# A change to a kernel

A Trainium2 kernel in raw Bass. Each change is traced through the code before it is run; then its result is given, and at the end why.

## The inputs

From the reference program:

~~~python
D_MODEL = 1024
BATCH = 1
SEQ = 256
DEPTH = 2
CTX_LEN = 256
GRID_W = 64
EPS = 1e-6
SSM_WIDTH = 512
SSM_GROUP = 16
SSM_GROUPS = SSM_WIDTH // SSM_GROUP
SSM_STATE = 64
DT_MIN = 0.001
DT_MAX = 0.1
RET_WIDTH = 512
RET_HEADS = 4
RET_HEAD_DIM = RET_WIDTH // RET_HEADS
RET_CHUNK = 128
ROPE_BASE = 10000.0
PEER_HEADS = 8
PEER_NKEYS = 128
PEER_EXPERTS = PEER_NKEYS * PEER_NKEYS
PEER_DKEY = 128
PEER_TOPK = 16
PEER_BLOCK = 128
IN_COLS = SSM_WIDTH + 4 * RET_WIDTH + 2 * D_MODEL
IN_SPLITS = (SSM_WIDTH, SSM_WIDTH + RET_WIDTH, SSM_WIDTH + 2 * RET_WIDTH,
             SSM_WIDTH + 3 * RET_WIDTH, SSM_WIDTH + 4 * RET_WIDTH,
             SSM_WIDTH + 4 * RET_WIDTH + D_MODEL)
kernel_name = "hybrid_s5_retention_peer_diffusion_trunk"
~~~

The reference program's inputs, by name, type and shape:

~~~text
x: float32 [1, 256, 1024]
c: float32 [1, 1024]
ctx: float32 [1, 256, 1024]
c_ctx: float32 [1024]
w_mod: float32 [2, 1024, 6144]
b_mod: float32 [2, 6144]
norm1_g: float32 [2, 1024]
norm2_g: float32 [2, 1024]
w_in: float32 [2, 1024, 4608]
ssm_B_re: float32 [2, 32, 64, 16]
ssm_B_im: float32 [2, 32, 64, 16]
ssm_C_re: float32 [2, 32, 16, 64]
ssm_C_im: float32 [2, 32, 16, 64]
ssm_D: float32 [2, 512]
ssm_lam_re_f: float32 [2, 32, 64]
ssm_lam_im_f: float32 [2, 32, 64]
ssm_log_dt_f: float32 [2, 32]
ssm_lam_re_b: float32 [2, 32, 64]
ssm_lam_im_b: float32 [2, 32, 64]
ssm_log_dt_b: float32 [2, 32]
w_ssm_glu: float32 [2, 512, 2048]
ret_decay_f: float32 [2, 4]
ret_decay_b: float32 [2, 4]
w_ret_up: float32 [2, 512, 1024]
w_out: float32 [2, 1024, 1024]
peer_w_q: float32 [2, 1024, 1024]
peer_sub_keys: float32 [2, 8, 2, 128, 64]
peer_u: float32 [2, 16384, 1024]
peer_v: float32 [2, 16384, 1024]
final_norm_g: float32 [1024]
~~~

## The kernel

This version passes the check below. Parts that the changes do not touch are left out, as marked.

~~~python
import math
from contextlib import ExitStack
import concourse.bass as bass
import numpy as np
from concourse import mybir
P = 128
DM = 1024
KD = DM // P
CTX, SEQ = 256, 256
TL = CTX + SEQ
DEPTH = 2
SSM = 512
# ... lines 13 to 15 left out
GRID_W = 64
EPS = 1e-6
NH, NK, TOPK = 8, 128, 16
CANDS = TOPK + (TOPK - 1) * TOPK // 2
HALF = 64
RING = 4
SLOT = 2048
MOD_UNITS = 24
# ... lines 24 to 26 left out
MERGE_UNITS, OUT_UNITS, WQ_UNITS = 8, 4, 4
# ... lines 28 to 37 left out
C_N = 693
# ... lines 39 to 50 left out
LANES = DEPTH * NG
B_FRE, B_FIM, B_BRE, B_BIM, B_RE, B_IM, B_CRE, B_CIM = range(8)
STAGES = [("mod", 0, 0)]
for _l in range(DEPTH):
# ... lines 55 to 74 stand in the diff
        out[st] = base
        base += units_of(st)
    return out
BASE = first_units()
# ... lines 79 to 93 stand in the diff
    return [s for s in STAGES if s[0] in ("norm1", "norm2", "final")].index(st)
class Chain:
    def __init__(self, eng, sem):
        self.eng, self.sem, self.n, self.extra = eng, sem, 0, None
    def value(self):
        return self.n if self.extra is None else self.extra + self.n
    def link(self, ins):
        self.mark(ins)
        self.eng.wait_ge(self.sem, self.value())
# ... lines 103 to 105 left out
    def loop(self, i, per):
        self.start, self.per, self.extra = self.n, per, i * per
    def end(self, turns):
        assert self.n - self.start == self.per, (self.n - self.start, self.per)
        self.n, self.extra = self.start + turns * self.per, None
def build_program(nc, a, until=None):
    stages = STAGES if until is None else STAGES[:until]
    ctx = ExitStack()
    with ctx:
        def sb(name, shape, dt=F32, on=ctx):
            return on.enter_context(nc.sbuf_tensor(name, shape, dt))
        def sem(name):
            return ctx.enter_context(nc.semaphore(name))
        lend = ExitStack()
        xT = sb("xT", [P, KD, TL], on=lend)
        lend.close()
        lend = ExitStack()
        hot = sb("hot", [P, 4, 2, 4, P], on=lend)
        lend.close()
        ehi = sb("ehi", [P, 4, DM], F32R)
        cst = sb("cst", [P, C_N])
# ... lines 127 to 129 left out
        modT = sb("modT", [P, DEPTH, 6, KD, 2])
# ... lines 131 to 135 left out
        zeros = sb("zeros", [P, P])
# ... lines 137 to 188 left out
        first = ExitStack()
# ... lines 190 to 192 left out
        first = ExitStack()
# ... lines 194 to 197 left out
        wlB = sb("wlB", [P, 2, 256], F32R, on=first)
        first.close()
        sb("first_space", [P, KD * 2 * 384 + 3 * 384], on=peer)
        over = ExitStack()
        gateB = sb("gateB", [P, NK, 256], on=over)
        over.close()
        h2n = sb("h2n", [P, DM], on=peer)
# ... lines 205 to 210 stand in the diff
        ga = sb("ga", [P, NK], on=over)
# ... lines 212 to 218 stand in the diff
        rs2 = sb("rs2", [P, 256], on=over)
        h2T = sb("h2T", [P, KD, 256], on=over)
        mrow1 = sb("mrow1", [P, 6 * DM], on=over)
        qrT = sb("qrT", [P, NH, 256], on=over)
        keys = sb("keys", [P, NH, 256], on=over)
        sc = sb("sc", [P, 2, NH * 2, NK], on=over)
        sc2 = sb("sc2", [P, 4, NK], on=over)
# ... lines 226 to 240 left out
        over = ExitStack()
        yout = sb("yout", [P, 3, DM], on=over)
        over.close()
        over = ExitStack()
# ... lines 245 to 247 left out
        ps = ctx.enter_context(nc.psum_tensor("ps", [P, 8, 512], F32))
# ... lines 249 to 253 left out
        x_low_back, x_half_back, x_back = sem("x_low_back"), sem("x_half_back"), sem("x_back")
# ... lines 255 to 276 left out
        gates_on, sg_ready, m_ready, x_ready = sem("gates_on"), sem("sg_ready"), sem("m_ready"), sem("x_ready")
# ... lines 278 to 281 left out
        hot_ready, gate_ps, gate_ready = sem("hot_ready"), sem("gate_ps"), sem("gate_ready")
        uhi_ready, ulo_ready, vhi_ready, vlo_ready = sem("uhi_ready"), sem("ulo_ready"), sem("vhi_ready"), sem("vlo_ready")
        a_ready, act_ready, w_ready, y_ready, y_col = (
# ... lines 285 to 290 stand in the diff
        ident = cst[:, C_ID:C_ID + P]
        iota = cst[:, C_IOTA:C_IOTA + P]
        eps = cst[:, C_EPS:C_EPS + 1]
# ... lines 294 to 297 left out
        def arrived(eng, u, i=None, per=0):
            n = 16 * (u // RING + 1)
            eng.wait_ge(unit_in[u % RING], n if i is None else i * (16 * per // RING) + n)
        def unit_used(eng, u, i=None, per=0):
            n = u // RING + 1
            eng.wait_ge(used[u % RING], n if i is None else i * (per // RING) + n)
# ... lines 304 to 306 left out
        def count(eng, s, n):
            eng.wait_ge(s, n + CREDIT[s.name])
# ... lines 309 to 314 left out
        def gather_arrived(eng, slot, i):
            eng.wait_ge(gather_in[slot % 2], i * 32 + 16 * (slot // 2 + 1))
        block = ctx.enter_context(nc.Block())
        @block.sync
        def _(sp):
            sp.dma_start(cst[:, :], a["consts"]).then_inc(const_in, 16)
            sp.dma_start(par[:, :], a["params"]).then_inc(const_in, 16)
            sp.dma_start(xT[:, :, :], a["x_t"]).then_inc(const_in, 16)
            def load(u, src, i=None, per=0):
                n = u // RING
                if i is None:
                    if n >= 1:
                        sp.wait_ge(used[u % RING], n)
                else:
                    sp.wait_ge(used[u % RING], i * (per // RING) + n)
                w = src.shape[-1]
                sp.dma_start(ring[:, u % RING, 0:w], src).then_inc(unit_in[u % RING], 16)
            def stream(u, src, count):
                head = RING if u < RING else 0
                for k in range(head):
                    load(u + k, src[k])
                turns_ = (count - head) // RING
                with sp.Fori(0, turns_) as i:
                    for k in range(RING):
                        load(u + head + k, src[bass.ds(i * RING + (head + k), 1)].rearrange("o p n -> (o p) n"), i, RING)
            for st in stages:
# ... lines 341 to 344 left out
                elif kind == "front":
                    for k in range(FRONT_UNITS):
                        load(u + k, a["w_front"][l, k])
                    sp.wait_ge(h_ready, KD * (norms_before(("norm1", l, 0)) + 1))
                    sp.dma_start(mcst[:, :], a["mixer_consts"]).then_inc(mcst_in, 16)
                elif kind == "s5":
                    def taps(i):
                        n = 4 * l + i
                        sp.wait_ge(kbar_ready, n + 1)
                        scratch = a["k_scratch"][n]
                        sp.dma_start(scratch, kbar[:, :, :]).then_inc(k_out, 16)
                        sp.wait_ge(k_out, 16 * (n + 1))
                        for b in range(T8):
                            src = scratch.rearrange("(j r) g x -> r g j x", j=4)[0:16, :, :, 16 * b:16 * b + P]
                            dst = mk[16 * b:16 * b + 16, :, :].rearrange("p (g j) x -> p g j x", g=2)
                            sp.dma_start(dst, src).then_inc(m_in, 16)
# ... lines 361 to 374 left out
                elif kind == "merge":
                    stream(u, a["w_merge"][l], MERGE_UNITS)
                    stream(u + MERGE_UNITS, a["w_out"][l], OUT_UNITS)
                elif kind == "route":
                    stream(u, a["w_q"][l], WQ_UNITS)
                    if h == 1:
                        sp.wait_ge(h_ready, KD * (norms_before(("norm2", l, h)) + 1))
                        sp.dma_start(keys[:, :, :], a["keys"][l]).then_inc(keys_in, 16)
# ... lines 383 to 391 stand in the diff
                    sp.wait_ge(stored, 16)
        @block.gpsimd
        def _(pool):
            for st in stages:
                kind, l, h = st
                if kind == "route":
                    p = passes_before(st)
                    if p + 1 == routes_by(l):
                        pool.wait_ge(h_ready, KD * (norms_before(("norm2", l, h)) + 1))
                        pool.dma_start(a["x_scratch"], xT[:, :, :]).then_inc(x_held, 16)
                    for tb in range(2):
                        pool.wait_ge(eq_ready, 2 * p + tb + 1)
                        e4 = eq[:, tb, 0, :, :].rearrange("p (h k) a -> p h k a", h=NH)
                        t4 = topf[:, tb, 0::2, :].unsqueeze(2).to_broadcast([P, NH, TOPK, TOPK])
                        pool.tensor_tensor(e4, e4, t4, ALU.mult).then_inc(eq_times, 1)
                elif kind == "experts":
# ... lines 408 to 427 stand in the diff
            def mm(out, w, x, start, stop, **k):
                return pe.matmul(out, w, x, start=start, stop=stop, **k)
            def norm_mean(st, sqb, w):
                n = norms_before(st)
                for k in range(KD):
                    pe.wait_ge(sq_ready, KD * n + k + 1)
                    last = mm(ps[:, 7, 0:w], cst[:, C_ONES_D:C_ONES_D + P], sqb[:, k, :], k == 0, k == KD - 1)
# ... lines 435 to 453 left out
            for st in stages:
# ... lines 455 to 489 left out
                elif kind == "s5":
                    lo, hi = layer_width(l)
                    w_ = hi - lo
# ... lines 493 to 634 left out
                elif kind == "merge":
                    lo, hi = layer_width(l)
                    w_ = hi - lo
                    pe.wait_ge(ys_ready, 4 * (l + 1))
                    pe.wait_ge(yr_ready, l + 1)
                    for j in range(MERGE_UNITS):
# ... lines 641 to 644 left out
                        for part in range(3):
                            src = gT if part == 2 else uT
# ... lines 647 to 651 left out
                    for j in range(OUT_UNITS):
                        v = u + MERGE_UNITS + j
                        arrived(pe, v)
                        if j >= 2:
                            pe.wait_ge(x_ready, X_COUNT[st] + j - 1)
# ... lines 657 to 662 left out
                elif kind == "route":
                    p = passes_before(st)
                    def queries(k):
                        arrived(pe, u + k)
                        if k >= 2:
                            pe.wait_ge(qr_ready, WQ_UNITS * p + k - 1)
# ... lines 669 to 676 left out
                    def scores(k):
                        pe.wait_ge(qr_ready, WQ_UNITS * p + k + 1)
                        if k >= 2:
                            pe.wait_ge(score_ready, WQ_UNITS * p + k - 1)
# ... lines 681 to 691 left out
                    pe.wait_ge(score_ready, WQ_UNITS * (p + 1))
# ... lines 693 to 698 left out
                    for tb in range(2 if h else 1):
                        for k in range(3):
                            last = pe.transpose(ps[:, tb, k * P:(k + 1) * P], pick[:, tb, k, :], ident)
                    if not h:
                        for c in range(KD):
# ... lines 704 to 727 stand in the diff
                        hi, lo_ = ehi[:, k % 2, :], elo[:, v % RING, 0:DM]
                        for c in range(KD):
                            s_ = slice(c * P, (c + 1) * P)
                            if l:
                                mm(ps[:, 4 + k % 4, :], hi[:, s_], h2[:, c, :, :].rearrange("p s t -> p (s t)"), c == 0, False)
                                last = mm(ps[:, 4 + k % 4, 0:256], lo_[:, s_], h2[:, c, 0, :], False, c == KD - 1)
                            else:
                                o = ps[:, 6 + k % 2, 0:384]
                                mm(o, hi[:, s_], h2[:, c, 0, :], c == 0, False)
                                mm(o, hi[:, s_], h2[:, c, 1, :], False, False)
                                last = mm(o, lo_[:, s_], h2[:, c, 0, :], False, c == KD - 1)
                        last.then_inc(a_ready, 1)
                    def down(k, i):
                        v = u + k
                        pe.wait_ge(vlo_ready, i * RING + (ub + k + 1))
                        count(pe, w_ready, i * RING + (ub + k + 1))
                        hi, lo_ = ehi[:, 2 + k % 2, :], elo[:, v % RING, DM:2 * DM]
                        for tb in range(tiles):
                            t_ = slice(tb * P, (tb + 1) * P)
                            for w_, val in ((wh, hi), (wh, lo_), (wl, hi)):
                                for n in range(2):
                                    last = mm(ps[:, 2 * tb + n, :], w_[:, k % 2, t_], val[:, n * 512:(n + 1) * 512],
# ... lines 750 to 781 stand in the diff
            act.wait_ge(const_in, 48)
            def squares(st, sqb, lo, w):
                for k in range(KD):
                    act.activation(sqb[:, k, :], xT[:, k, lo:lo + w], ACT.Square).then_inc(sq_ready, 1)
# ... lines 786 to 789 left out
            def shifted(st, dst, w, lo, row):
                n = norms_before(st)
                for k in range(KD):
                    act.wait_ge(h_scaled, KD * n + k + 1)
                    for hf in range(w // 256):
                        side = hf if w > 256 else lo // CTX
# ... lines 796 to 802 left out
            def mod_rows(u, row, first, n, bank):
                with act.Fori(0, n // RING) as i:
                    for k in range(RING):
                        unit_used(act, u + k, i, RING)
                        act.activation(row[:, bass.ds(i * (256 * RING) + 256 * (first + k), 256)],
                                       ps[:, bank + k, 0:256], ACT.Copy).then_inc(mod_row, 1)
            for st in stages:
                kind, l, h = st
                u = BASE[st]
                if kind == "mod":
# ... lines 813 to 821 left out
                    act.activation(sp_(S_COS), sp_(S_T2), ACT.Sin, scale=-1.0,
                                   bias=cst[:, C_HPI:C_HPI + 1]).then_inc(s5_trig, 1)
                    stddev(("norm1", 0, 0), rs1, TL)
                    mod_rows(u, mrow0, 0, MOD_UNITS, 0)
                elif kind == "norm1":
                    if l:
                        act.wait_ge(x_ready, X_COUNT[st])
                        act.wait_ge(x_back, 16 * passes_done(st))
# ... lines 830 to 832 left out
                elif kind == "norm2" or kind == "final":
                    act.wait_ge(x_ready, X_COUNT[st])
                    if passes_done(st):
                        act.wait_ge(x_back, 16 * passes_done(st))
# ... lines 837 to 840 left out
                elif kind == "front":
# ... lines 842 to 847 left out
                    for k in range(FRONT_UNITS):
                        unit_used(act, u + k)
                        b = 2 * (k % 2)
                        if k < 4:
                            src = ps[:, b:b + 2, :].rearrange("p b (t c) -> p (b t) c", c=256)
                            if k < 2:
                                dst = unat[:, 16 * k:16 * k + 16, :, :].rearrange("p g r c -> p r g c")
                                src = src.rearrange("p r (g c) -> p r g c", c=16)
                            else:
                                dst = vN[:, :, (k - 2) * 256:(k - 1) * 256]
                        else:
                            dst, src = kT[:, 2 * k - 8:2 * k - 6, :], ps[:, b:b + 2, :]
                        act.activation(dst, src, ACT.Copy).then_inc(proj_out, 1)
                elif kind == "s5":
                    lo, hi = layer_width(l)
                    w_ = hi - lo
# ... lines 864 to 912 left out
                    for i in range(S5_ITER):
                        ahead = i + 1 < S5_ITER
# ... lines 915 to 929 left out
                elif kind == "ret":
# ... lines 931 to 939 left out
                    for hd in range(RH):
                        act.wait_ge(o_ps, l * RH + hd + 1)
                        act.activation(oT[:, hd, lo:hi], ps[:, 6 + hd % 2, lo:hi], ACT.Copy).then_inc(o_copied, 1)
# ... lines 943 to 948 left out
                elif kind == "merge":
                    lo, hi = layer_width(l)
                    w_ = hi - lo
                    act.wait_ge(yr_ready, l + 1)
                    for j in range(MERGE_UNITS):
# ... lines 954 to 956 left out
                        act.activation(sgb[:, j % 2, 0:w_], ps[:, 2 + j % 2, 0:w_], ACT.Sigmoid).then_inc(sg_ready, 1)
                elif kind == "route":
                    p = passes_before(st)
                    def scores_out(k):
                        act.wait_ge(score_out, WQ_UNITS * p + k + 1)
                        b = 2 + 2 * (k % 2)
                        act.activation(sc[:, :, 4 * k:4 * k + 4, :].rearrange("p t a n -> p t (a n)"), ps[:, b:b + 2, :],
                                       ACT.Copy).then_inc(score_ready, 1)
                    for k in range(WQ_UNITS):
                        unit_used(act, u + k)
                        act.activation(qrT[:, 2 * k:2 * k + 2, :],
                                       ps[:, k % 2, :].rearrange("p (a b) -> p a b", a=2), ACT.Copy).then_inc(qr_ready, 1)
# ... lines 969 to 978 left out
                    idxT = peer_tiles(l)[1]
                    if h:
                        act.activation(idxT[:, :, 0:256].rearrange("p k (b t) -> p b k t", b=2),
                                       ps[:, 0:2, 0:3 * P].rearrange("p b (k t) -> p b k t", k=3), ACT.Copy
                                       ).then_inc(pick_col, 1)
                    else:
                        act.activation(h2n[:, :], ps[:, 4:6, :].rearrange("p b d -> p (b d)"), ACT.Copy)
# ... lines 986 to 1015 stand in the diff
                        if k >= 2 or not isinstance(i, int):
                            act.wait_ge(a_ready, i * RING + (ub + k - 1))
                        act.activation(ehi[:, k % 2, :], ring[:, (u + k) % RING, 0:DM], ACT.Copy).then_inc(uhi_ready, 1)
# ... lines 1019 to 1028 stand in the diff
                        unit_used(act, u + k - 2, i, RING)
                        act.activation(ehi[:, 2 + k % 2, :], ring[:, (u + k) % RING, DM:2 * DM], ACT.Copy
                                       ).then_inc(vhi_ready, 1)
                        if not l:
                            gathered(k, i)
                        act.wait_ge(a_ready, i * RING + (ub + k + 1))
                        count(act, w_ready, i * RING + (ub + k - 1))
                        if l:
                            act.activation(actT[:, k % 2, :], ps[:, 4 + k % 4, 0:256], ACT.Copy).then_inc(a_copied, 1)
                            act.wait_ge(sum_ready, i * RING + (k + 1))
                            act.activation(actT[:, k % 2, :], actT[:, k % 2, :], ACT.Gelu).then_inc(act_ready, 1)
                        else:
# ... lines 1041 to 1057 stand in the diff
            link = own.link
            v = nc.vector
            dve.wait_ge(const_in, 48)
            for s_ in (mod_row, gate_ready, gate_ps, w_ready):
                dve.sem_inc(s_, CREDIT[s_.name])
# ... lines 1063 to 1065 left out
            def normed(st, rs, w, dst, lo, gains, done):
                if st != ("norm1", 0, 0):
                    inverted(st, rs, w)
                for k in range(KD):
                    for hf in range(w // 256):
                        side = hf if w > 256 else lo // CTX
                        s_ = slice(hf * 256, hf * 256 + 256)
# ... lines 1073 to 1089 left out
            for st in stages:
# ... lines 1091 to 1142 left out
                elif kind == "front":
# ... lines 1144 to 1147 left out
                    turns = scr[:, 2:4, :].rearrange("p a b -> p (a b)")[:, 0:NG * 17].rearrange("p (a b) -> p a b", b=17).bitcast(I32)
# ... lines 1149 to 1323 left out
                elif kind == "merge":
# ... lines 1325 to 1333 left out
                    for j in range(OUT_UNITS):
                        unit_used(dve, u + MERGE_UNITS + j)
                        for t in range(2):
                            for side in range(lo // CTX, 2):
                                k = 2 * j + t
                                xs = xT[:, k, CTX * side:CTX * side + 256]
# ... lines 1340 to 1343 left out
                elif kind == "route":
# ... lines 1345 to 1418 left out
                    if not h:
                        dve.wait_ge(pick_ready, p + 1)
                        v.tensor_copy(gval[:, :], pick[:, 1, 2, :])
                        link(v.scalar_tensor_tensor(place[:, 0:P], pick[:, 1, 0, :], float(NK), pick[:, 1, 1, :],
                                                    ALU.mult, ALU.add))
                        v.tensor_copy(gidx[:, :], place[:, 0:P]).then_inc(gidx_ready, 1)
                    half = next_mod(st)
# ... lines 1426 to 1478 stand in the diff
                        r = (u + k) % RING
                        v.tensor_tensor(elo[:, r, DM:2 * DM], ring[:, r, DM:2 * DM], ehi[:, 2 + b, :].bitcast(F32),
                                        ALU.subtract).then_inc(vlo_ready, 1)
                        if l:
                            dve.wait_ge(a_copied, i * RING + (k + 1))
                            v.tensor_tensor(actT[:, b, :], actT[:, b, :], ps[:, 4 + k % 4, 256:512], ALU.add
                                            ).then_inc(sum_ready, 1)
                        else:
# ... lines 1487 to 1519 stand in the diff
    c[:, C_ONES_D:C_ONES_D + P] = 1.0 / DM
    c[:, C_ONES_H:C_ONES_H + P] = 1.0 / P
    c[:, C_IOTA:C_IOTA + P] = np.arange(P)
# ... lines 1523 to 1543 left out
    for d in range(P):
        at = (t // GRID_W if d < 64 else t % GRID_W).astype(np.float32) * freqs[d % 32]
# ... lines 1546 to 1551 left out
def layouts(i):
# ... lines 1553 to 1556 left out
    def tiles(w, per, n=P):
# ... lines 1558 to 1565 left out
    glu, up = f("w_ssm_glu"), f("w_ret_up")
# ... lines 1567 to 1606 left out
def kernel(**inputs):
    import concourse.bacc as bacc
    from concourse.bass_utils import run_bass_kernel_spmd
    nc = bacc.Bacc("TRN2", target_bir_lowering=False, num_devices=1, dynamic_dma_scratch_size=8192)
    arrays = layouts(inputs)
# ... lines 1612 to 1617 stand in the diff
    got = r.results[0]["out_t"]
    return np.ascontiguousarray(got.transpose(1, 0, 2).reshape(DM, SEQ).T)[None]
~~~

## The check

Each version is built for the chip and then run in the instruction-level simulator with its race detector on. The run must end, and the outputs must be finite and agree with the reference within bounds. A version can fail by a data race, a semaphore race, a deadlock, NaN or inf, wrong values, a read of memory that it has not written, or a refusal by the build. The simulator fills memory that was never written with NaN and refuses most reads of bytes that still belong to an earlier tile.

## Change 1, to the kernel above

~~~diff
--- before.py
+++ after.py
@@ -55,20 +55,15 @@
     STAGES += [("norm1", _l, 0), ("front", _l, 0), ("s5", _l, 0), ("ret", _l, 0), ("merge", _l, 0)]
     for _h in ((1, 0) if _l < DEPTH - 1 else (1,)):
         STAGES += [("norm2", _l, _h), ("route", _l, _h)]
-    for _s in range(2 if _l < DEPTH - 1 else 1):
-        STAGES += [("gates", _l, _s), ("experts", _l, _s)]
+    STAGES += [("gates", _l, 0), ("experts", _l, 0)]
 STAGES += [("final", 0, 1)]
 def next_mod(stage):
     return {("route", 0, 1): 0, ("route", 0, 0): 1}.get(stage)
 def dense_tokens(l):
     return 384 if l < DEPTH - 1 else 256
-def sweep_units(l):
-    return NK // 2 if l < DEPTH - 1 else NK
-def closes(stage):
-    return stage[0] == "experts" and (stage[1] == DEPTH - 1 or stage[2] == 1)
 def units_of(stage):
     return {"mod": MOD_UNITS, "front": FRONT_UNITS, "s5": 4 * S5_ITER, "ret": DIST_UNIT,
-            "merge": MERGE_UNITS + OUT_UNITS, "route": WQ_UNITS + MOD_UNITS // 2 * (next_mod(stage) is not None), "experts": sweep_units(stage[1])}.get(stage[0], 0)
+            "merge": MERGE_UNITS + OUT_UNITS, "route": WQ_UNITS + MOD_UNITS // 2 * (next_mod(stage) is not None), "experts": NK}.get(stage[0], 0)
 def first_units():
     base, out = 0, {}
     for st in STAGES:
@@ -79,15 +74,18 @@
 X_COUNT, _n = {}, 0
 for _st in STAGES:
     X_COUNT[_st] = _n
-    _n += OUT_UNITS if _st[0] == "merge" else closes(_st)
+    _n += OUT_UNITS if _st[0] == "merge" else _st[0] == "experts"
 def passes_before(st):
     return [s for s in STAGES if s[0] == "norm2"].index(("norm2", st[1], st[2]))
 def passes_done(st):
-    return sum(closes(s) for s in STAGES[:STAGES.index(st)])
+    return sum(s[0] == "experts" for s in STAGES[:STAGES.index(st)])
 def units_before(st):
-    return sum(sweep_units(s[1]) for s in STAGES[:STAGES.index(st)] if s[0] == "experts")
+    return NK * passes_done(st)
 def groups_before(st):
     return sum(dense_tokens(s[1]) // 4 for s in STAGES[:STAGES.index(st)] if s[0] == "gates")
+NEAR, BACK = NK // 2, 16
+def spills_before(st):
+    return sum(dense_tokens(s[1]) // 8 for s in STAGES[:STAGES.index(st)] if s[0] == "gates" and s[1] < DEPTH - 1)
 def routes_by(l):
     return 2 if l < DEPTH - 1 else 3
 def norms_before(st):
@@ -205,6 +203,9 @@
         gidx = sb("gidx", [P, NK], U32, on=peer)
         gval = sb("gval", [P, NK], on=peer)
         over = ExitStack()
+        spill = sb("spill", [P, 2, NK - NEAR, 8], on=over)
+        over.close()
+        over = ExitStack()
         actA = sb("actA", [P, 2, 384], on=over)
         whA = sb("whA", [P, 2, 384], F32R, on=over)
         wlA = sb("wlA", [P, 2, 384], F32R, on=over)
@@ -212,7 +213,7 @@
         gw = sb("gw", [P, NK], on=over)
         gbuf = sb("gbuf", [P, 2, 2 * DM], on=over)
         yg = sb("yg", [P, DM], on=over)
-        gateA = sb("gateA", [P, NK // 2, 384], on=over)
+        gateA = sb("gateA", [P, 384 // 8, NEAR, 8], on=over)
         over.close()
         over = ExitStack()
         sq2 = sb("sq2", [P, KD, 256], on=over)
@@ -285,6 +286,8 @@
             sem("a_ready"), sem("act_ready"), sem("w_ready"), sem("y_ready"), sem("y_col"))
         gidx_ready, dot_ready, gw_ready, acc_done = sem("gidx_ready"), sem("dot_ready"), sem("gw_ready"), sem("acc_done")
         acc_zero = sem("acc_zero")
+        gate_back = sem("gate_back")
+        spill_out = [sem(f"spill_out{b}") for b in range(2)]
         gather_in = [sem(f"gather_in{b}") for b in range(2)]
         y_copied, a_copied, sum_ready = sem("y_copied"), sem("a_copied"), sem("sum_ready")
         fin_ready = sem("fin_ready")
@@ -383,9 +386,32 @@
                     half = next_mod(st)
                     if half is not None:
                         stream(u + WQ_UNITS, a["w_mod"][l + 1, MOD_UNITS // 2 * half:MOD_UNITS // 2 * (half + 1)], MOD_UNITS // 2)
+                elif kind == "gates" and l < DEPTH - 1:
+                    gb, e = groups_before(st), BASE[("experts", l, 0)]
+                    for k in range(RING):
+                        load(e + k, a["experts"][l, k])
+                    with sp.Fori(0, dense_tokens(l) // 16) as i:
+                        for b in range(2):
+                            count(sp, gate_ready, i * 4 + (gb + 2 * b + 2))
+                            sp.dma_start(a["gate_scratch"][bass.ds(i * 2 + b, 1)].rearrange("o p n t -> (o p) n t"),
+                                         spill[:, b, :, :]).then_inc(spill_out[b], 16)
+                elif kind == "experts" and l < DEPTH - 1:
+                    back = a["gate_scratch"].rearrange("m p n t -> p m n t")
+                    def turns(first, n):
+                        with sp.Fori(0, n) as i:
+                            for k in range(RING):
+                                load(u + first + k, a["experts"][l, bass.ds(i * RING + (first + k), 1)].rearrange(
+                                    "o p n -> (o p) n"), i, RING)
+                    for b in range(NEAR // BACK):
+                        turns(RING + BACK * b, BACK // RING)
+                        s_ = slice(BACK * b, BACK * (b + 1))
+                        for parity in range(2):
+                            sp.wait_ge(spill_out[parity], 8 * spills_before(st))
+                        count(sp, w_ready, units_before(st) + BACK * (b + 1))
+                        sp.dma_start(gateA[:, :, s_, :], back[:, :, s_, :]).then_inc(gate_back, 16)
+                    turns(RING + NEAR, (NK - NEAR) // RING - 1)
                 elif kind == "experts":
-                    n = sweep_units(l)
-                    stream(u, a["experts"][l, n * h:n * (h + 1)], n)
+                    stream(u, a["experts"][l], NK)
                 elif kind == "final":
                     sp.wait_ge(fin_ready, KD)
                     sp.dma_start(a["out"], fout[:, :, :]).then_inc(stored, 16)
@@ -408,20 +434,19 @@
                     if l < DEPTH - 1:
                         pool.wait_ge(gidx_ready, 1)
                         pool.wait_ge(pick_col, 2)
-                        for k in range(NK // 2 * h, NK // 2 * (h + 1)):
+                        for k in range(NK):
                             if k >= 2:
                                 pool.wait_ge(acc_done, k - 1)
                             pool.indirect_dma_start(gbuf[:, k % 2, :], None, a["expert_rows"],
                                                     bass.IndirectOffsetOnAxis(gidx[:, k:k + 1], 0)
                                                     ).then_inc(gather_in[k % 2], 16)
-                    if closes(st):
-                        lo_, up_ = slice(0, KD // 2), slice(KD // 2, KD)
-                        mine, other = slice(CTX, TL), slice(0, CTX)
-                        pool.wait_ge(a_ready, units_before(st) + sweep_units(l))
-                        pool.dma_start(xT[:, lo_, :], a["x_scratch"][:, lo_, :]).then_inc(x_low_back, 16)
-                        pool.wait_ge(y_ready, l + 1)
-                        pool.dma_start(xT[:, up_, mine], a["x_scratch"][:, up_, mine]).then_inc(x_half_back, 16)
-                        pool.dma_start(xT[:, up_, other], a["x_scratch"][:, up_, other]).then_inc(x_back, 16)
+                    lo_, up_ = slice(0, KD // 2), slice(KD // 2, KD)
+                    mine, other = slice(CTX, TL), slice(0, CTX)
+                    pool.wait_ge(a_ready, units_before(st) + NK)
+                    pool.dma_start(xT[:, lo_, :], a["x_scratch"][:, lo_, :]).then_inc(x_low_back, 16)
+                    pool.wait_ge(y_ready, l + 1)
+                    pool.dma_start(xT[:, up_, mine], a["x_scratch"][:, up_, mine]).then_inc(x_half_back, 16)
+                    pool.dma_start(xT[:, up_, other], a["x_scratch"][:, up_, other]).then_inc(x_back, 16)
         @block.tensor
         def _(pe):
             pe.wait_ge(const_in, 48)
@@ -704,24 +729,22 @@
                             last = pe.transpose(ps[:, 4 + c // 4, (c % 4) * P:(c % 4) * P + P], h2T[:, c, P:2 * P], ident)
                     last.then_inc(pick_ps, 1)
                 elif kind == "gates":
-                    gb, nj = groups_before(st), sweep_units(l)
+                    gb = groups_before(st)
                     with pe.Fori(0, dense_tokens(l) // 16) as i:
                         for g in range(4):
                             count(pe, gate_ready, i * 4 + (gb + g - 3))
                             pe.wait_ge(hot_ready, i * 4 + (gb + g + 1))
                             pe.wait_ge(hot_times, i * 4 + (gb + g + 1))
-                            o = ps[:, 4 + g, :] if l else ps[:, 6 + g // 2, (g % 2) * 256:(g % 2) * 256 + 256]
                             for t in range(4):
-                                last = mm(o[:, t * nj:(t + 1) * nj], hot[:, g, 0, t, :], hot[:, g, 1, t, 0:nj], True, True)
+                                last = mm(ps[:, 4 + g, t * P:(t + 1) * P], hot[:, g, 0, t, :], hot[:, g, 1, t, :], True, True)
                             last.then_inc(gate_ps, 1)
                 elif kind == "experts":
-                    ub, nu, tiles = units_before(st), sweep_units(l), dense_tokens(l) // P
+                    ub, tiles = units_before(st), dense_tokens(l) // P
                     h2, _, _, _, wh, wl = peer_tiles(l)
                     count(pe, gate_ready, groups_before(st))
                     pe.wait_ge(pick_col, routes_by(l))
-                    if h == 0:
-                        for b in range(2 * tiles):
-                            mm(ps[:, b, :], zeros[:, :], cst[:, 0:512], True, False)
+                    for b in range(2 * tiles):
+                        mm(ps[:, b, :], zeros[:, :], cst[:, 0:512], True, False)
                     def up(k, i):
                         v = u + k
                         pe.wait_ge(ulo_ready, i * RING + (ub + k + 1))
@@ -750,32 +773,31 @@
                                               False, False)
                         last.then_inc(used[v % RING], 1)
                     up(0, 0)
-                    with pe.Fori(0, nu // RING - 1) as i:
+                    with pe.Fori(0, NK // RING - 1) as i:
                         for k in range(RING):
                             up(k + 1, i)
                             down(k, i)
                     for k in range(RING):
                         if k < RING - 1:
-                            up(k + 1, nu // RING - 1)
-                        down(k, nu // RING - 1)
-                    if closes(st):
-                        for b in range(2 * tiles):
-                            last = mm(ps[:, b, :], zeros[:, :], cst[:, 0:512], False, True)
-                        last.then_inc(y_ready, 1)
-                        if l:
-                            for tb in range(2):
-                                pe.wait_ge(y_copied, 3 + tb + 1)
-                                for d in range(KD):
-                                    last = pe.transpose(ps[:, 4 + d // 2, (d % 2) * 256 + tb * P:(d % 2) * 256 + tb * P + P],
-                                                        yout[:, tb, d * P:(d + 1) * P], ident)
-                        else:
-                            pe.wait_ge(y_copied, 3)
-                            pe.wait_ge(acc_done, NK)
+                            up(k + 1, NK // RING - 1)
+                        down(k, NK // RING - 1)
+                    for b in range(2 * tiles):
+                        last = mm(ps[:, b, :], zeros[:, :], cst[:, 0:512], False, True)
+                    last.then_inc(y_ready, 1)
+                    if l:
+                        for tb in range(2):
+                            pe.wait_ge(y_copied, 3 + tb + 1)
                             for d in range(KD):
-                                s_ = slice(d * P, (d + 1) * P)
-                                for q, part in enumerate((yout[:, 2, s_], yg[:, s_], yout[:, 0, s_], yout[:, 1, s_])):
-                                    last = pe.transpose(ps[:, d, q * P:(q + 1) * P], part, ident)
-                        last.then_inc(y_col, 1)
+                                last = pe.transpose(ps[:, 4 + d // 2, (d % 2) * 256 + tb * P:(d % 2) * 256 + tb * P + P],
+                                                    yout[:, tb, d * P:(d + 1) * P], ident)
+                    else:
+                        pe.wait_ge(y_copied, 3)
+                        pe.wait_ge(acc_done, NK)
+                        for d in range(KD):
+                            s_ = slice(d * P, (d + 1) * P)
+                            for q, part in enumerate((yout[:, 2, s_], yg[:, s_], yout[:, 0, s_], yout[:, 1, s_])):
+                                last = pe.transpose(ps[:, d, q * P:(q + 1) * P], part, ident)
+                    last.then_inc(y_col, 1)
         @block.scalar
         def _(act):
             own = Chain(act, act_own)
@@ -986,30 +1008,34 @@
                         act.activation(idxT[:, :, 256:384], ps[:, 0, 0:3 * P].rearrange("p (k t) -> p k t", k=3), ACT.Copy
                                        ).then_inc(pick_col, 1)
                 elif kind == "gates":
-                    gb, nj, ng = groups_before(st), sweep_units(l), dense_tokens(l) // 4
+                    gb, ng = groups_before(st), dense_tokens(l) // 4
                     _, idxT, gate, _, _, _ = peer_tiles(l)
                     def columns(n):
                         count(act, gate_ps, gb + n + 2)
-                        dst = gate[:, :, 4 * n:4 * n + 8]
+                        b, m = 4 + n % 4, n // 2
+                        src = ps[:, b:b + 2, :].rearrange("p b (t n) -> p n b t", n=NK)
                         if l:
-                            b = 4 + n % 4
-                            src = ps[:, b:b + 2, :].rearrange("p b (t n) -> p n b t", n=nj)
-                            dst = dst.rearrange("p n (b t) -> p n b t", b=2)
+                            dst = gate[:, :, 4 * n:4 * n + 8].rearrange("p n (b t) -> p n b t", b=2)
+                            act.activation(dst, src, ACT.Copy).then_inc(gate_ready, 2)
                         else:
-                            src = ps[:, 6 + n // 2 % 2, :].rearrange("p (t n) -> p n t", n=nj)
-                        act.activation(dst, src, ACT.Copy).then_inc(gate_ready, 2)
+                            near, far = gate[:, m, :, :], spill[:, m % 2, :, :]
+                            act.activation(near.rearrange("p n (b t) -> p n b t", b=2), src[:, 0:NEAR, :, :], ACT.Copy)
+                            if m >= 2:
+                                act.wait_ge(spill_out[m % 2], 16 * (m // 2))
+                            act.activation(far.rearrange("p n (b t) -> p n b t", b=2), src[:, NEAR:NK, :, :], ACT.Copy
+                                           ).then_inc(gate_ready, 2)
                     for n in range(ng):
                         act.wait_ge(hot_eq, gb + n + 1)
                         for t in range(3):
                             k = 4 * n + t
-                            o = hot[:, n % 4, 1, t, 0:nj]
+                            o = hot[:, n % 4, 1, t, :]
                             last = act.activation(o, o, ACT.Copy, scale=idxT[:, 2, k:k + 1])
                         last.then_inc(hot_times, 1)
                         if n % 2 and n > 2:
                             columns(n - 3)
                     columns(ng - 2)
                 elif kind == "experts":
-                    ub, nu = units_before(st), sweep_units(l)
+                    ub = units_before(st)
                     actT = peer_tiles(l)[3]
                     def u_high(k, i):
                         arrived(act, u + k, i, RING)
@@ -1019,10 +1045,12 @@
                     act.wait_ge(x_held, 16 * (l + 1))
                     u_high(0, 0)
                     u_high(1, 0)
+                    if not l:
+                        for parity in range(2):
+                            act.wait_ge(spill_out[parity], 8 * spills_before(st))
                     def gathered(k, i):
-                        s_ = nu * h + k
-                        act.wait_ge(dot_ready, i * RING + (s_ + 1))
-                        at = slice(s_, s_ + 1) if isinstance(i, int) and i == 0 else bass.ds(i * RING + s_, 1)
+                        act.wait_ge(dot_ready, i * RING + (k + 1))
+                        at = bass.ds(i * RING + k, 1)
                         own.link(act.activation(ga[:, at], ga[:, at], ACT.Gelu))
                         act.activation(gw[:, at], ga[:, at], ACT.Copy, scale=gval[:, at]).then_inc(gw_ready, 1)
                     def step(k, i, ahead):
@@ -1041,17 +1069,16 @@
                             act.activation(actT[:, k % 2, :], ps[:, 6 + k % 2, 0:384], ACT.Gelu).then_inc(act_ready, 1)
                         if ahead:
                             u_high(k + 2, i)
-                    with act.Fori(0, nu // RING - 1) as i:
+                    with act.Fori(0, NK // RING - 1) as i:
                         own.loop(i, 0 if l else RING)
                         for k in range(RING):
                             step(k, i, True)
-                        own.end(nu // RING - 1)
+                        own.end(NK // RING - 1)
                     for k in range(RING):
-                        step(k, nu // RING - 1, k < 2)
-                    if closes(st):
-                        act.wait_ge(y_ready, l + 1)
-                        for tb in range(dense_tokens(l) // P):
-                            act.activation(yout[:, tb, :], ps[:, 2 * tb:2 * tb + 2, :], ACT.Copy).then_inc(y_copied, 1)
+                        step(k, NK // RING - 1, k < 2)
+                    act.wait_ge(y_ready, l + 1)
+                    for tb in range(dense_tokens(l) // P):
+                        act.activation(yout[:, tb, :], ps[:, 2 * tb:2 * tb + 2, :], ACT.Copy).then_inc(y_copied, 1)
         @block.vector
         def _(dve):
             own = Chain(dve, dve_own)
@@ -1426,53 +1453,48 @@
                     if half is not None:
                         mod_tables(l + 1, 3 * half, 3 * half + 3, 2)
                 elif kind == "gates":
-                    gb, nj = groups_before(st), sweep_units(l)
+                    gb = groups_before(st)
                     idxT = peer_tiles(l)[1]
                     dve.wait_ge(pick_col, routes_by(l))
                     dve.wait_ge(x_held, 16 * (l + 1))
-                    if h:
-                        unit_used(dve, u - 1)
-                    keys_ = iota[:, nj * h:nj * (h + 1)]
                     for n in range(dense_tokens(l) // 4):
                         g, k = n % 4, 4 * n + 3
                         count(dve, gate_ps, gb + n - 3)
-                        v.tensor_tensor(hot[:, g, 1, 0:3, 0:nj], keys_.unsqueeze(1).to_broadcast([P, 3, nj]),
-                                        idxT[:, 1, 4 * n:4 * n + 3].unsqueeze(2).to_broadcast([P, 3, nj]), ALU.is_equal
+                        v.tensor_tensor(hot[:, g, 1, 0:3, :], iota.unsqueeze(1).to_broadcast([P, 3, P]),
+                                        idxT[:, 1, 4 * n:4 * n + 3].unsqueeze(2).to_broadcast([P, 3, P]), ALU.is_equal
                                         ).then_inc(hot_eq, 1)
-                        v.tensor_scalar(hot[:, g, 1, 3, 0:nj], keys_, idxT[:, 1, k:k + 1], idxT[:, 2, k:k + 1],
+                        v.tensor_scalar(hot[:, g, 1, 3, :], iota, idxT[:, 1, k:k + 1], idxT[:, 2, k:k + 1],
                                         ALU.is_equal, ALU.mult)
                         v.tensor_tensor(hot[:, g, 0, :, :], iota.unsqueeze(1).to_broadcast([P, 4, P]),
                                         idxT[:, 0, 4 * n:4 * n + 4].unsqueeze(2).to_broadcast([P, 4, P]), ALU.is_equal
                                         ).then_inc(hot_ready, 1)
                 elif kind == "experts":
-                    ub, nu = units_before(st), sweep_units(l)
+                    ub = units_before(st)
                     _, _, gate, actT, wh, wl = peer_tiles(l)
                     def u_low(k, i):
                         dve.wait_ge(uhi_ready, i * RING + (ub + k + 1))
                         r = (u + k) % RING
                         v.tensor_tensor(elo[:, r, 0:DM], ring[:, r, 0:DM], ehi[:, k % 2, :].bitcast(F32), ALU.subtract
                                         ).then_inc(ulo_ready, 1)
-                    if not l and not h:
+                    if not l:
                         v.memset(yg[:, :], 0.0).then_inc(acc_zero, 1)
                     u_low(0, 0)
                     u_low(1, 0)
                     def dot(k, i):
-                        s_ = nu * h + k
-                        gather_arrived(dve, s_, i)
-                        at = slice(s_, s_ + 1) if isinstance(i, int) and i == 0 else bass.ds(i * RING + s_, 1)
+                        gather_arrived(dve, k, i)
+                        at = bass.ds(i * RING + k, 1)
                         rows = gbuf[:, k % 2, 0:DM]
                         v.scalar_tensor_tensor(rows, rows, 1.0, h2n[:, :], ALU.mult, ALU.mult, accum_out=ga[:, at]
                                                ).then_inc(dot_ready, 1)
                     def add_row(k, i):
-                        s_ = nu * h + k
-                        dve.wait_ge(gw_ready, i * RING + (s_ + 1))
+                        dve.wait_ge(gw_ready, i * RING + (k + 1))
                         dve.wait_ge(acc_zero, 1)
-                        dve.wait_ge(acc_done, i * RING + s_)
-                        at = slice(s_, s_ + 1) if isinstance(i, int) and i == 0 else bass.ds(i * RING + s_, 1)
+                        dve.wait_ge(acc_done, i * RING + k)
+                        at = bass.ds(i * RING + k, 1)
                         v.scalar_tensor_tensor(yg[:, :], gbuf[:, k % 2, DM:2 * DM], gw[:, at], yg[:, :], ALU.mult, ALU.add
                                                ).then_inc(acc_done, 1)
-                    def step(k, i, ahead):
-                        b = k % 2
+                    def step(k, i, ahead, first=0):
+                        b, k = k % 2, first + k
                         if not l:
                             dot(k, i)
                         dve.wait_ge(vhi_ready, i * RING + (ub + k + 1))
@@ -1487,33 +1509,46 @@
                             add_row(k, i)
                         dve.wait_ge(act_ready, i * RING + (ub + k + 1))
                         unit_used(dve, u + k - 2, i, RING)
-                        g = gate[:, bass.ds(i * RING + k, 1), :].rearrange("p o t -> p (o t)")
-                        link(v.tensor_tensor(actT[:, b, :], actT[:, b, :], g, ALU.mult))
+                        w_ = actT[:, b, :]
+                        if l:
+                            g = gate[:, bass.ds(i * RING + k, 1), :].rearrange("p o t -> p (o t)")
+                        else:
+                            g = gate[:, :, bass.ds(i * RING + k % NEAR, 1), :].rearrange("p m o t -> p m (o t)")
+                            w_ = w_.rearrange("p (m t) -> p m t", t=8)
+                        link(v.tensor_tensor(w_, w_, g, ALU.mult))
                         link(v.tensor_copy(wh[:, b, :], actT[:, b, :]))
                         v.tensor_tensor(wl[:, b, :], actT[:, b, :], wh[:, b, :].bitcast(F32), ALU.subtract
                                         ).then_inc(w_ready, 1)
                         if ahead:
                             u_low(k + 2, i)
-                    with dve.Fori(0, nu // RING - 1) as i:
-                        own.loop(i, 2 * RING)
-                        for k in range(RING):
-                            step(k, i, True)
-                        own.end(nu // RING - 1)
+                    def turns(first, n):
+                        with dve.Fori(0, n) as i:
+                            own.loop(i, 2 * RING)
+                            for k in range(RING):
+                                step(k, i, True, first)
+                            own.end(n)
+                    if l:
+                        turns(0, NK // RING - 1)
+                    else:
+                        turns(0, NEAR // RING)
+                        for q in range((NK - NEAR) // BACK):
+                            dve.wait_ge(gate_back, 16 * (q + 1))
+                            at_end = NEAR + BACK * (q + 1) == NK
+                            turns(NEAR + BACK * q, BACK // RING - at_end)
                     for k in range(RING):
-                        step(k, nu // RING - 1, k < 2)
-                    if closes(st):
-                        dve.wait_ge(x_low_back, 16 * (l + 1))
-                        dve.wait_ge(y_col, l + 1)
-                        for k in range(KD):
-                            if k == KD // 2:
-                                dve.wait_ge(x_half_back, 16 * (l + 1))
-                                if not l:
-                                    dve.wait_ge(x_back, 16)
-                            for side in range(l, 2):
-                                xs = xT[:, k, CTX * side:CTX * side + 256]
-                                y_ = ps[:, 4 + k // 2, (k % 2) * 256:(k % 2) * 256 + 256] if l else ps[:, k, CTX * side:CTX * side + 256]
-                                last = v.scalar_tensor_tensor(xs, y_, modT[:, l, 5, k, side:side + 1], xs, ALU.mult, ALU.add)
-                        last.then_inc(x_ready, 1)
+                        step(k, 0, k < 2, NK - RING)
+                    dve.wait_ge(x_low_back, 16 * (l + 1))
+                    dve.wait_ge(y_col, l + 1)
+                    for k in range(KD):
+                        if k == KD // 2:
+                            dve.wait_ge(x_half_back, 16 * (l + 1))
+                            if not l:
+                                dve.wait_ge(x_back, 16)
+                        for side in range(l, 2):
+                            xs = xT[:, k, CTX * side:CTX * side + 256]
+                            y_ = ps[:, 4 + k // 2, (k % 2) * 256:(k % 2) * 256 + 256] if l else ps[:, k, CTX * side:CTX * side + 256]
+                            last = v.scalar_tensor_tensor(xs, y_, modT[:, l, 5, k, side:side + 1], xs, ALU.mult, ALU.add)
+                    last.then_inc(x_ready, 1)
 def constants():
     c = np.zeros((P, C_N), np.float32)
     c[:, C_ID:C_ID + P] = np.eye(P)
@@ -1612,6 +1647,7 @@
     aps = {k: nc.dram_tensor(f"in_{k}", a.shape, F32, kind="ExternalInput").ap() for k, a in arrays.items()}
     aps["out"] = nc.dram_tensor("out_t", (P, KD, SEQ), F32, kind="ExternalOutput").ap()
     aps["x_scratch"] = nc.dram_tensor("x_scratch", (P, KD, TL), F32, kind="Internal").ap()
+    aps["gate_scratch"] = nc.dram_tensor("gate_scratch", (384 // 8, P, NK - NEAR, 8), F32, kind="Internal").ap()
     aps["k_scratch"] = nc.dram_tensor("k_scratch", (4 * DEPTH, P, 2, 240), F32, kind="Internal").ap()
     build_program(nc, aps)
     r = run_bass_kernel_spmd(nc, [{f"in_{k}": a for k, a in arrays.items()}], core_ids=[0])
~~~

### Trace

1. The diff, hunk by hunk.
- Stages: layer 0 has one gates and one experts stage of NK=128. `X_COUNT`, `passes_done` and `units_before` follow. `NEAR, BACK = 64, 16` and `spills_before` are new.
- SBUF: `spill` [P,2,64,8] is overlaid on the start of the `actA` group. `gateA` becomes [P,48,64,8].
- Semaphores: `gate_back` and `spill_out[0..1]` are new.
- SP: four early loads and 48 spill DMAs in gates; loads mixed with four return DMAs in experts.
- Pool: 128 gathers, then the x returns.
- PE: gates use banks 4..7 in both layers; experts zero banks 0..5 in layer 0.
- ACT: `columns` writes a near and a far part; a `spill_out` wait comes before the sweep.
- DVE: hot tiles with 128 keys, `step(..., first)`, `turns`, waits on `gate_back`.
- DRAM: `gate_scratch` (48,P,64,8).

2. Space and overlay. `spill` is 2·64·8·4 = 4096 bytes. Its stack closes before `actA` is allocated, so it covers `actA` (3072 bytes) and the first 1024 bytes of `whA`. `gateA` keeps 24576 floats. Are `actA` and `whA` written while spill DMAs still read? ACT waits `spill_out[parity] >= 8 * spills_before(st)` = 8·48 = 384, which is 24 DMAs of 16 on each parity, before any step writes `actT`. DVE writes `wh` only after `act_ready`, which comes behind that wait. `sq2` also starts there; its PE reads precede the gate matmuls in PE order, and `columns` waits for `gate_ps`. No overlap survives.

3. Gates, PSUM. Group n writes bank 4+n%4, and `columns(n)` for even n reads banks 4,5 or 6,7. PE for n=4 waits for `gate_ready` gb+1, and `columns(0)` raises it by 2, so banks 4 and 5 are free. At n=50 the wait is gb+47, which needs 48, the columns through n=46: bank 6 was read by that call. At n=95 the need is gb+92, covered by columns(90). Route h=0 left h2 transposes in banks 4:6. ACT reads them into `h2n` before its `pick_col` increment in FIFO order; DVE waits for `pick_col` 2 before the first hot tile, and PE waits for `hot_ready`. Experts zero banks 0..5 after `count(pe, gate_ready, groups_before(st))`, 96 groups, so the last column copy has finished.

4. Spill ring. SP for m=2i+b waits for gb+4i+2b+2, i.e. 2(m+1) increments. m=0 needs 2, m=23 needs 48, m=47 needs 96; ACT calls `columns` 48 times by 2. ACT for m=2 waits for `spill_out[0] >= 16`, for m=47 `spill_out[1] >= 16*23`. The DMA of m+2 is issued only after the copy that waited for the DMA of m. Thus each parity has at most one DMA in flight, and its counts have one meaning. The ACT operands are [P,64,2,4] on both sides, legal for an fp32 PSUM read and SBUF write.

5. Could SP hold back loads that the spills need? Its first four loads of the expert units wait for `used` counts of earlier route units, which PE raises in route without gates. The early loads therefore create no cycle.

6. Load counts. 4 in gates; `turns(4,4)` units 4..19; then 20..35, 36..51, 52..67; last `turns(68, 15)` units 68..127. Total 128. The wait for `w_ready` ub+16 comes after units through 19 are issued; DVE step 15 with look-ahead of two needs unit 17 at most. For b=3 it needs ub+64, with units through 67 issued. No hang.

7. DVE indices. `turns(0,16)` covers 0..63, then first = 64, 80, 96 with 4 turns, and 112 with 3; the tail has first=124. The slots k%64 are 0.., 16.., 32.., 48..59 and 60..63. Links are 2 per step, equal to `own.loop(i, 2 * RING)`. `w_` is [P,48,8], and g after the merge of a size-1 dimension is [P,48,8]. Token 8m+t matches the columns. In layer 1, i=0 with k=124..127 gives the right slices. `gather_arrived` for k=124, i=0 waits for 16·63 on parity 0, the 63rd gather there. These agree.

8. Return DMAs: write hazards. DMA b overwrites `gateA[:, :, 16b:16b+16, :]` after `w_ready` ub+16(b+1), so DVE has read those gates. Its source is complete, since both `spill_out` waits stand at 384. Source and destination are [P,48,16,8], partition first. Data for keys 64+16b.. land in slots 16b... This side is sound.

9. Return DMAs: the completion count. All four carry `.then_inc(gate_back, 16)` on one semaphore. DVE first touches it with `dve.wait_ge(gate_back, 16 * (q + 1))`, q=0, after step 63. Does anything make DMA 0 complete before DMA 1 is issued? Between them SP executes `turns(20,4)`, whose waits are on `used`, the `spill_out` waits already met, and `w_ready` ub+32. `used` comes from PE `down`, `w_ready` from DVE steps 16..31, which read the untouched near gates. None depends on `gate_back`. The same holds for DMA 2 (ub+48) and DMA 3 (ub+64). So DMAs 0, 1 and 2 may be in flight together, and DMA 3 is issued concurrently with the DVE wait.

10. Can same-queue order rescue it? The Trainium skill's page on DMA says completion is not FIFO per issuing engine, and that two in-flight DMAs sharing one semaphore can meet a wait meant for the first: each adds its 16 in separate engine increments. Here `gate_back >= 16` can be met by DMA 1, or by 12 from DMA 0 and 4 from DMA 1. Only the wait for 64 is unambiguous; 16, 32 and 48 are not. The intermediate unit loads have their own `unit_in` semaphores and prove nothing about DMA 0.

11. Consequence. DVE step 64 reads `gateA[:, :, 0, :]`, written by DMA 0, behind a wait that another DMA can satisfy. That also makes the read formally unordered. DMA 0 was issued some 48 steps earlier, so values would usually be right; the fault is in the meaning of the count. Contrast step 4, where the parity pair gives each wait one possible set of increments.

12. Remaining places. Pool waits for `a_ready` ub+128 before returning low x over `ehi[:, 0:2]`, and `y_ready` before the upper half. In layer 0 the accumulation into banks 0..5 stays open from one zeroing to one closing matmul. Three extra semaphores are a small growth; the total cannot be formed from the printed lines.

13. Weighing. Build, spill ring, indices and bank use hold. The one fault is `gate_back`, shared by four DMAs whose completions nothing orders while DVE waits for partial counts. It exists on every schedule as an ambiguous wait; the data race on `gateA` is its consequence, and wrong values would need a real reordering. The forecast is a semaphore race at the first `gate_back` waits; the residual doubt is whether the detector credits one queue with ordered completions.

Verdict before the run: it fails with a semaphore race (chance of passing: 14 in 100).

### Result

The version passed the check. It also gave the right result on a Trainium2 chip.

## Why change 1 passed

A near version failed with a semaphore race:

~~~text
SemaphoreRace: Activation (I-6073) waits for semaphore $199 spill_out >= 16, which can be met by SP (I-410) (incremented it to 16) and also by SP (I-420) (incremented it to 32): on hardware the wait may pass after either.
~~~

From that version to this one:

~~~diff
--- before.py
+++ after.py
@@ -287,5 +287,6 @@
         gidx_ready, dot_ready, gw_ready, acc_done = sem("gidx_ready"), sem("dot_ready"), sem("gw_ready"), sem("acc_done")
         acc_zero = sem("acc_zero")
-        spill_out, gate_back = sem("spill_out"), sem("gate_back")
+        gate_back = sem("gate_back")
+        spill_out = [sem(f"spill_out{b}") for b in range(2)]
         gather_in = [sem(f"gather_in{b}") for b in range(2)]
         y_copied, a_copied, sum_ready = sem("y_copied"), sem("a_copied"), sem("sum_ready")
@@ -394,5 +395,5 @@
                             count(sp, gate_ready, i * 4 + (gb + 2 * b + 2))
                             sp.dma_start(a["gate_scratch"][bass.ds(i * 2 + b, 1)].rearrange("o p n t -> (o p) n t"),
-                                         spill[:, b, :, :]).then_inc(spill_out, 16)
+                                         spill[:, b, :, :]).then_inc(spill_out[b], 16)
                 elif kind == "experts" and l < DEPTH - 1:
                     back = a["gate_scratch"].rearrange("m p n t -> p m n t")
@@ -405,5 +406,6 @@
                         turns(RING + BACK * b, BACK // RING)
                         s_ = slice(BACK * b, BACK * (b + 1))
-                        sp.wait_ge(spill_out, 16 * (spills_before(st)))
+                        for parity in range(2):
+                            sp.wait_ge(spill_out[parity], 8 * spills_before(st))
                         count(sp, w_ready, units_before(st) + BACK * (b + 1))
                         sp.dma_start(gateA[:, :, s_, :], back[:, :, s_, :]).then_inc(gate_back, 16)
@@ -1020,5 +1022,5 @@
                             act.activation(near.rearrange("p n (b t) -> p n b t", b=2), src[:, 0:NEAR, :, :], ACT.Copy)
                             if m >= 2:
-                                act.wait_ge(spill_out, 16 * (spills_before(st) + m - 1))
+                                act.wait_ge(spill_out[m % 2], 16 * (m // 2))
                             act.activation(far.rearrange("p n (b t) -> p n b t", b=2), src[:, NEAR:NK, :, :], ACT.Copy
                                            ).then_inc(gate_ready, 2)
@@ -1045,5 +1047,6 @@
                     u_high(1, 0)
                     if not l:
-                        act.wait_ge(spill_out, 16 * spills_before(st))
+                        for parity in range(2):
+                            act.wait_ge(spill_out[parity], 8 * spills_before(st))
                     def gathered(k, i):
                         act.wait_ge(dot_ready, i * RING + (k + 1))
~~~

Two sets of counts could have broken: `spill_out` and `gate_back`.

In the near version both spill DMAs of a turn raised one `spill_out`. ACT at m=2 waited for 16 with DMA 1 possibly in flight. The message names that pair: SP raised it to 16 and also to 32. Now `.then_inc(spill_out[b], 16)` with `act.wait_ge(spill_out[m % 2], 16 * (m // 2))` leaves one DMA in flight per semaphore, since the copy before DMA m+2 waits for DMA m.

`gate_back` stays single, yet its DMAs are spaced by completed loads. DMA 0 precedes `turns(20, 4)`, units 20 to 35. DMA 1 waits for `w_ready` at 32, so DVE finished step 31, which needs unit 31 arrived. That load was issued behind DMA 0 on SP. The Trainium skill's DMA page says an engine's semaphore increment lands only after every earlier write from that SDMA engine. With 128 partitions outermost, each transfer uses all 16 engines, so unit 31's full count covers DMA 0's data and increments. Units 47 and 63 do the same for DMAs 1 and 2. Each partial wait has one meaning.

The deciding rule joins the skill page to the code's waits. That the checker reasons this way is likely; no message shows it.

The trace in hindsight. Steps 9 and 10 went wrong. Step 9 asked only whether a wait before DMA 1 names `gate_back`, and concluded that DMAs 0, 1 and 2 may be in flight together. Step 10 added that the unit loads "prove nothing about DMA 0".

The printed code links them: `count(sp, w_ready, units_before(st) + BACK * (b + 1))` at b=1 needs step 31, hence `arrived(act, u + k, i, RING)` for unit 31, a load issued after DMA 0. Step 10 used the page's sentence on a later k=1 DMA against an earlier k=16 one, but left out its strongly ordered increment and never worked out k, which is 16 on both sides here. The mix "12 from DMA 0 and 4 from DMA 1" therefore cannot arise.

Step 11's unordered read of `gateA` and step 13's "exists on every schedule" fall with it. Step 4 was right and had already closed the fault that the near version shows.

To carry over. When several DMAs raise one semaphore and a reader waits for partial counts, check whether the issue of each comes after the reader's wait for the count before it, or waits for the full completion of the DMA before it, or of a load issued after that DMA on the same queue, where both use all 16 engines. For DMAs that SP issues, without any such order between the DMAs that a partial count takes in and the later ones, as in the near version's back-to-back spills, the partial count is ambiguous, unless the reader already knows the DMAs that meet it complete, by a wait for their full completion or for that of such a later load.
